# A change to a kernel

A Trainium2 kernel in raw Bass. Each change is traced through the code before it is run; then its result is given, and at the end why.

## The inputs

From the reference program:

~~~python
D_MODEL = 2048
BATCH = 1
SEQ = 256
DEPTH = 1
DEC_BATCH = 8
DEC_SEQ = 1
PAST_LEN = 2048
PAGE_SIZE = 128
N_HEADS = 8
HEAD_DIM = 64
V_DIM = 2 * HEAD_DIM
ATTN_QK_WIDTH = N_HEADS * 2 * HEAD_DIM
ATTN_V_WIDTH = N_HEADS * V_DIM
SSM_WIDTH = D_MODEL // 2
SSM_GROUP = 16
N_GROUPS = SSM_WIDTH // SSM_GROUP
STATE_DIM = 64
D_FF = 5504
CONV_W = 3
NUM_BUCKETS = 32
MAX_EXACT = NUM_BUCKETS // 2
MAX_DISTANCE = 128
Q_BLOCK = 128
LN_EPS = 1e-5
NEG_INF = -1e30
Q_END = ATTN_QK_WIDTH
K_END = 2 * ATTN_QK_WIDTH
V_END = K_END + ATTN_V_WIDTH
U_END = V_END + SSM_WIDTH
GA_END = U_END + D_MODEL
IN_WIDTH = GA_END + D_MODEL
kernel_name = 'diffattn_s5_gated_convffn_deepnorm_step'
~~~

The reference program's inputs, by name, type and shape:

~~~text
x_prompt: float32 [1, 256, 2048]
x_sample: float32 [8, 1, 2048]
cache_k: float32 [1, 160, 128, 8, 2, 64]
cache_v: float32 [1, 160, 128, 8, 128]
state_ssm_re: float32 [1, 8, 64, 64]
state_ssm_im: float32 [1, 8, 64, 64]
state_conv: float32 [1, 8, 2, 11008]
page_table: int32 [8, 16]
rel_bias: float32 [32, 8]
w_in: float32 [1, 2048, 8192]
lambda_q1: float32 [1, 64]
lambda_k1: float32 [1, 64]
lambda_q2: float32 [1, 64]
lambda_k2: float32 [1, 64]
subln_g: float32 [1, 128]
ssm_a_re: float32 [1, 64, 64]
ssm_a_im: float32 [1, 64, 64]
ssm_log_dt: float32 [1, 64]
ssm_b_re: float32 [1, 64, 64, 16]
ssm_b_im: float32 [1, 64, 64, 16]
ssm_c_re: float32 [1, 64, 16, 64]
ssm_c_im: float32 [1, 64, 16, 64]
ssm_d: float32 [1, 1024]
w_glu: float32 [1, 1024, 1024]
w_proj_attn: float32 [1, 1024, 2048]
w_proj_ssm: float32 [1, 1024, 2048]
w_out: float32 [1, 2048, 2048]
ln1_g: float32 [1, 2048]
ln1_b: float32 [1, 2048]
w_up: float32 [1, 2048, 11008]
conv_w: float32 [1, 3, 11008]
conv_b: float32 [1, 11008]
w_down: float32 [1, 5504, 2048]
ln2_g: float32 [1, 2048]
ln2_b: float32 [1, 2048]
~~~

## The kernel

This version passes the check below. Parts that the changes do not touch are left out, as marked.

~~~python
from contextlib import ExitStack
import numpy as np
import concourse.bass as bass
from concourse import mybir
ALU = mybir.AluOpType
ACT = mybir.ActivationFunctionType
AX = mybir.AxisListType
F32 = mybir.dt.float32
I32 = mybir.dt.int32
F32R = mybir.dt.float32r
P = 128
D = 2048
T = 256
B = 8
N = T + B
# ... lines 16 to 22 left out
S = 64
# ... lines 24 to 64 left out
def wait(eng, sem, value):
    if isinstance(value, int) and value <= 0:
        return
    eng.wait_ge(sem, value)
# ... lines 69 to 71 left out
    def did(self, ins):
        ins.then_inc(self.sem, 1)
        self.n += 1
        return self.n
    def wait(self, n=None):
        wait(self.eng, self.sem, self.base + (self.n if n is None else n))
# ... lines 78 to 116 left out
PROJ, OUT = PROJ0 + KT, PROJ0 + 2 * KT
UP = OUT + 2 * FT
LN_BASE = (KT, 2 * KT + 2 * FT)
SPLIT_UP, SPLIT_DOWN = OUT - PROJ0, UP - PROJ0
def build(nc, a, out, scratch):
    with ExitStack() as ctx:
# ... lines 123 to 134 left out
        ones = sb("ones", P)
# ... lines 136 to 151 left out
        NW = N + 2
        gy_hi, gy_lo = overlay(("skip_x_and_hidden", KT * N + 6 * N), ("scaled_sums_hi", KT * NW), ("scaled_sums_lo", KT * NW))
# ... lines 154 to 169 left out
        BIAS = 23936
        bias = [work[:, BIAS + 256 * j:BIAS + 256 * (j + 1)] for j in range(2)]
# ... lines 172 to 177 left out
        o_rows, times, q_rows, xf = cut(256), cut(T), cut(P), cut(2 * PAIRS)
        cut = cutter(work, 21760, 23936)
        score = [cut(288) for _ in range(2)] + [work[:, 12384:12672]]
        s_sb, ax0, sums, w_new = cut(768), cut(512), cut(256), cut(64)
        qk_new, qk_smp = work[:, 19584:19648], work[:, 19648:19712]
        cut = cutter(work, 26048, 26936)
        v_t, v_rows, k_rows = [cut(T), work[:, BIAS + 1536:BIAS + 1792]], cut(T), cut(T)
        cut = cutter(work, 39384, 41496)
        tab = [cut(768) for _ in range(2)]
        p_diff_t = cut(384)
        cut = cutter(work, 41496, 42000)
        bias_pg, new_sc, v_smp = cut(256), cut(P), cut(64)
        cut = cutter(late_par, 0, 1784)
        rot, x_st, scan_par = cut(512), [cut(512) for _ in range(2)], cut(7 * PAIRS)
        cut = cutter(work, 4224, 12672)
        c_rows, b_work, b_pad, x0_rows, toep_rows, x0, lam_prod, whole, ax_tmp = (
            cut(2 * HT * P), cut(2048), cut(2048), cut(512), cut(384), cut(512), cut(P), cut(P), cut(512))
        whole = whole.bitcast(I32)
        s5_rows = yg
        x_rows = work[:, 15488:15488 + 3 * D].rearrange("p (c d) -> p c d", c=3)
        table = k_pages[0:NB + 1, 0:OH_COLS]
        xs_new, u_mask, y_mask = work[:, 19712:20224], work[:, 20224:20480], work[:, 20480:20736]
        xf_rows, xs_rows, kvs_rows = work[:, 20736:20992], work[:, 20992:21504], work[:, 21504:21760]
        gelu_t = work[:, 26936:29048]
        sq_prompt = work[:, 23936:25984]
        state_rows, par_rows, ln_rows = (work[:, 35288:37336], work[:, 37336:37848], work[:, 37848:38360])
        sq_sample, root_sample = times[:, 0:64], times[:, 64:128]
        mask4, signs, bias_nw = small[:, 320:324], small[:, 352:368], small[:, 432:496]
        bank = [ctx.enter_context(nc.psum_tensor(f"bank{i}", [P, 512], F32)) for i in range(8)]
        def chunk_weight(g, k, m):
            first = g % SLOTS * KT * P + (k * len(CHUNKS[g][0]) + m) * P
            return ring[:, first:first + P]
        def slot3(j, k0, k1):
            return ring[:, (j * KT + k0) * P:(j * KT + k1) * P].rearrange("p (k m) -> p k m", m=P)
        def rounded(t, k, width=N):
            return t[:, k * width:(k + 1) * width].bitcast(F32R)
        def weight(t, m, k):
            return rounded(t, (m % 2) * KT + k, P)
        def xtile(k):
            return xt[:, k * N:(k + 1) * N]
        def page(ring4, n):
            return ring4[:, n % 4 * KW:(n % 4 + 1) * KW]
        def key_page(n):
            j = n % K_PLACES
            return k_more if j == 4 else k_pages[:, j * KW:(j + 1) * KW]
        def half_page(n):
            return key_page(n // 2)[:, n % 2 * KW // 2:(n % 2 + 1) * KW // 2]
        def head_of(t, h, width=N):
            return t[:, h * N:h * N + width]
        x3 = xt.rearrange("p (k n) -> p k n", n=N)
        att3 = att.rearrange("p (h n) -> p h n", h=H)
        k_all3 = k_all.rearrange("p (h n) -> p h n", h=H)
        u3 = yg.rearrange("p (t n) -> p t n", t=HT)
        MT = mats.rearrange("p (t c) -> p t c", t=HT)
        fcut = cutter(late, 0, 2144)
        acc = [fcut(N) for _ in range(4)]
        th = [fcut(N) for _ in range(2)]
        up10 = fcut(2 * 10 * UP_PAIRS)
        up_rows = fcut(P)[0:2 * 10 * UP_PAIRS]
        lcut = cutter(work, 23936, 26048)
        one = [lcut(N) for _ in range(7)]
        std_sb, sum_y, sum_sq, mean_y, mean_sq = zip(one[:5], (acc[0], acc[1], acc[2], th[1], acc[3]))
        sq_y = one[5:7], [acc[3], th[0]]
# ... lines 241 to 246 stand in the diff
        y_packed = work[:, 34232:34360]
        std_packed = work[:, 34360:34360 + 4 * B]
        new_stats, stats = norm_stats[:, 0:P], norm_stats[:, N:2 * N]
        Y_CHUNKS = [(0, 0, 2), (0, 1, 3), (0, 2, 4), (1, 0, 1), (0, 3, 0), (1, 1, 7), (2, None, 6), (1, 2, 2), (1, 3, 3)]
        def sems(*names):
            return [sem(n) for n in names]
        wh_ready, wh_used, wl_ready, hn_ready = sems("weights_hi_ready", "weights_hi_used", "weights_lo_ready",
                                                     "h_unsplit_ready")
        ring_in = sems(*(f"weights_in{j}" for j in range(SLOTS)))
        k_in = sems(*(f"k_in{j}" for j in range(K_PLACES)))
        v_in = sems(*(f"v_in{j}" for j in range(4)))
        qb_in = sems("q_broadcast_in0", "q_broadcast_in1")
        xs_in, tab_in, par_in, lam_in, st_in = sems("x_in", "table_in", "params_in", "lambda_in", "state_in")
        rows_in, b_in, c_in, x0_in, page_in = sems("scan_rows_in", "b_in", "c_in", "x0_in", "pages_in")
        toep_out, q_out = sems("toeplitz_out", "q_rows_out")
        toep_in = sems("toeplitz_in0", "toeplitz_in1")
        k_stored, v_stored, out_stored, upr_stored, y_stored = sems(
            "k_stored", "v_stored", "out_stored", "up_rows_stored", "y_stored")
        rel_ready, const_ready, mt_zero, bpad_zero, times_ready = sems(
            "rel_ready", "constants_ready", "matrices_zeroed", "b_padding_zeroed", "times_ready")
        tr, tr_used = sems("setup_transposed", "setup_copied")
        x_piece = sems(*(f"x_piece_in{j}" for j in range(4)))
        x_act, x_dve = sems("x_copied_by_act", "x_copied_by_dve")
        s5_tr, s5_used, s5_act, s5_dve = sems("s5_transposed", "s5_copied", "s5_act_steps", "s5_dve_steps")
        lam_exp, acc_zero = sems("lambda_exp", "pv_sums_zeroed")
        pool_c, dve_c, act_c = sems("pool_chain", "dve_chain", "act_chain")
        slot_done, z_read, zv_read = sems("m_tiles_done", "m_tiles_read_by_act", "m_tiles_read_by_dve")
        mail, mail_read = sems("mail_ready", "mail_read")
        sc_half, sc_done, sc_read, exp_done, pd_ready = sems("scores_half_done", "scores_done", "scores_read", "exp_done", "p_diff_ready")
        tv_ready, tf_ready, tab_ready, b_done, xs_ready, c_done, xf_read, y_ready = sems(
            "turns_ready", "fractions_ready", "rotation_ready", "bu_done", "states_ready", "y_sums_done",
            "final_states_read", "y_ready")
        um_ready, bs_done, xn_ready, cs_done, cs_read, ys_ready = sems(
            "masked_u_ready", "sample_bu_done", "sample_states_ready", "sample_y_done", "sample_y_read", "sample_y_ready")
        qk_ready, smp_ready = sems("new_products_ready", "sample_columns_ready")
        kq_ready, k_free = sems("kq_ready", "k_pages_reduced")
        smax_ready, gmax_ready, ssub_ready, sexp_ready, lsum_ready, v_used = sems(
            "page_max_ready", "global_max_ready", "shifted_ready", "sample_exp_ready", "page_sum_ready", "v_pages_used")
        w_ready, o_copied = sems("map_weights_ready", "sample_pv_copied")
        gelu_act, gelu_dve = sems("gelu_act", "gelu_dve")
        sq_ready, ms_done, root_ready, att_ready, glu_t, ssm_ready, merged_ready, r_ready = sems(
            "squares_ready", "mean_squares", "roots_ready", "att_ready", "glu_tanh", "ssm_ready", "merged_ready",
            "residual_ready")
        late_tr, late_read = sems("late_params_transposed", "late_params_copied")
        first_mean, shifted, sq_done, sq_used, sum_ready, first_centred = sems(
            "first_tile_mean", "shifted_tiles", "shifted_squares", "squares_added", "sum_ready",
            "first_tiles_centred")
# ... lines 294 to 301 stand in the diff
            "statistics_rounded", "statistics_ready", "deviations_transposed")
        packed, stats_zero, new_ready = sems("sample_columns_packed", "sample_statistics_zeroed", "sample_statistics_ready")
        upt_done, upt_read, yt_done, yt_act, yt_dve = sems(
            "up_rows_transposed", "up_rows_copied", "y_transposed", "y_copied_by_act", "y_copied_by_dve")
        block = ctx.enter_context(nc.Block())
        def weights_of(what):
            kind, i = what
            if kind == "glu":
                return w_glu, i * P
            return w_in, {"q": 0, "k": SW, "v": 2 * SW, "u": 3 * SW, "g": 4 * SW}[kind] + i * P
        def load_weights(eng, g):
            group, c = CHUNKS[g]
            w, col = weights_of(group[0])
            width, rows, j = P * len(group), KT * P // len(group), g % SLOTS
            eng.dma_start(ring[:, j * KT * P:(j + 1) * KT * P].rearrange("p (k m) -> p k m", m=width),
                          w[c * rows:(c + 1) * rows, col:col + width].rearrange("(k p) m -> p k m", p=P)
                          ).then_inc(ring_in[j], 16)
        @block.sync
        def _(sp):
            def load_slot(n, j, *parts, split=False):
                if split:
                    sp.wait_ge(wl_ready, n - SLOTS - PROJ0 + 1)
                else:
                    sp.wait_ge(slot_done, FREED_BY[len(CHUNKS) - SLOTS + j] + 1)
                k0 = 0
                for w, rows, col in parts:
                    src = w[0:rows, bass.ds(col, P)].rearrange("(k p) m -> p k m", p=P)
                    sp.dma_start(slot3(j, k0, k0 + rows // P), src).then_inc(ring_in[j], 16)
                    k0 += rows // P
            def load_x(j):
                cols = slice(j * 4 * P, (j + 1) * 4 * P)
                sp.dma_start(x_rows[:, 0:2, cols], a["x_prompt"][0].rearrange("(c p) d -> p c d", p=P)[:, :, cols]
                             ).then_inc(x_piece[j], 16)
            load_x(0)
            sp.dma_start(x_rows[0:B, 2, :], a["x_sample"].rearrange("b o d -> (b o) d")).then_inc(xs_in, 16)
            load_x(1)
            load_weights(sp, 0)
            load_x(2)
            load_x(3)
            load_weights(sp, 1)
            for n, name in enumerate(("ssm_a_re", "ssm_a_im")):
                sp.dma_start(s5_rows[0:PAIRS, n * P:(n + 1) * P],
                             a[name][0].rearrange("(q g) s -> q (g s)", g=2)).then_inc(rows_in, 16)
            sp.dma_start(small[0:PAIRS, 0:2],
                         a["ssm_log_dt"].rearrange("o (q g) -> (o q) g", g=2)).then_inc(rows_in, 16)
            sp.dma_start(table, a["buckets"]).then_inc(tab_in, 16)
            sp.wait_ge(rel_ready, 1)
            sp.dma_start(small[0:NB, 32:32 + H], a["rel_bias"]).then_inc(tab_in, 16)
            sp.dma_start(page_no[0:1, :], a["page_table"].rearrange("(o b) g -> o (b g)", o=1)).then_inc(page_in, 16)
            load_weights(sp, 2)
            load_weights(sp, 3)
            for n, name in enumerate(("ssm_c_re", "ssm_c_im")):
                rows = c_rows[:, n * 1024:(n + 1) * 1024].rearrange("p (t e s) -> p t e s", t=HT, e=2)
                src = a[name][0].rearrange("(t g) c s -> (g c) t s", t=HT)
                for e in range(2):
                    sp.dma_start(rows[:, :, e, :], src).then_inc(c_in, 16)
            for n, name in enumerate(("ssm_b_re", "ssm_b_im")):
                sp.dma_start(b_work[:, n * 512:(n + 1) * 512].rearrange("p (q c) -> p q c", c=C),
                             a[name][0].rearrange("(q g) s c -> (g s) q c", g=2)).then_inc(b_in, 16)
            for r, name in enumerate(("state_ssm_re", "state_ssm_im")):
                for h in range(2):
                    sp.dma_start(x0_rows[:, (2 * r + h) * P:(2 * r + h + 1) * P],
                                 a[name][0, 4 * h:4 * h + 4].rearrange("b (q g) s -> (b q) (g s)", g=2)
# ... lines 365 to 375 left out
            def load_bias(h):
                wait(sp, sc_read, 2 * (h - 1))
                sp.dma_start(bias[h % 2], bass.AP(scratch.tensor, TOEP_AT + 384 * h, [[1, P], [1, 256]])
# ... lines 379 to 486 left out
            def load_up(i, pairs):
                for q in range(pairs):
                    for v in range(2):
                        load_slot(OUT + 12 * i + 2 * q + v, (2 * q + v) % SLOTS,
# ... lines 491 to 533 left out
        def _(pool):
# ... lines 535 to 540 left out
            for tensor, value in ((ones[:, :], 1.0), (mean_w[:, :], 1.0 / D), (v_mean_w[:, :], 1.0 / P),
# ... lines 542 to 585 left out
            def centre(k):
                if k < KT:
                    centred[k] = ch.did(pool.tensor_tensor(xtile(k), xtile(k), mean_y[0], ALU.add))
            def divide(k):
# ... lines 590 to 593 left out
                pool.tensor_tensor(xtile(k), xtile(k), std_sb[0], ALU.mult).then_inc(norm_ready, 1)
# ... lines 595 to 600 left out
            pool.wait_ge(gy_ready, KT + 1)
            centre(4)
            centre(5)
            pool.wait_ge(rstd_ready, 1)
# ... lines 605 to 621 left out
            pool.tensor_copy(std_packed.rearrange("p (g b) -> p g b", g=4), std_sb[1][:, T:N].unsqueeze(1).to_broadcast([P, 4, B])
# ... lines 623 to 628 left out
        def _(pe):
# ... lines 630 to 633 left out
            for _ in range(WARM):
                pe.matmul(bank[7][:, 0:P], ones[:, :], ones[:, :], start=True, stop=True)
# ... lines 636 to 664 left out
            def z_group(group, at={}):
                n, tiles = SLOT[group[0]], y_tiles if group[0][0] == "glu" else x_tiles
                per, step, done = KT // len(group), len(tiles) // 4, 0
                for c in range(len(tiles) // per):
                    g = CHUNK[group[0], c]
                    pe.wait_ge(ring_in[g % SLOTS], 16 * (g // SLOTS + 1))
                    for m in range(len(group)):
                        if c == 0:
                            wait(pe, z_read, n + m - 1)
                        for k in range(c * per, (c + 1) * per):
                            last = pe.matmul(bank[(n + m) % 2][:, 0:N], chunk_weight(g, k - c * per, m), tiles[k],
                                             start=(k == 0), stop=(k == len(tiles) - 1))
                            if k == len(tiles) - 1:
                                last.then_inc(slot_done, 1)
# ... lines 679 to 805 left out
            def global_max(b):
                post(("max", b))
                pe.wait_ge(gmax_ready, b + 1)
                pe.matmul(bank[2][:, 0:16], ones[0:16, :], small[0:16, 528:544], start=True, stop=True).then_inc(mail, 1)
            def denominators(b):
                post(("sums", b))
                pe.wait_ge(lsum_ready, b + 1)
                pe.matmul(bank[2][:, 0:32], ones[:, :], score[b % 3][:, 256:288], start=True, stop=True).then_inc(mail, 1)
# ... lines 814 to 842 left out
            def new_scores():
                post(("new_scores", 0))
                pe.wait_ge(qk_ready, 1)
                for j in range(2):
                    rows = slice(64 * j, 64 * j + 64)
                    last = pe.matmul(bank[2 + 2 * j][:, 0:64], ones[rows, :], qk_new[rows, :], start=True, stop=True)
# ... lines 849 to 973 left out
            def products(m, off, sums, width=N, between=None):
# ... lines 975 to 989 left out
                last.then_inc(slot_done, 1)
# ... lines 991 to 1009 left out
            def statistics(ln):
                pe.wait_ge(sum_ready, ln + 1)
                pe.matmul(bank[7][:, 0:N], mean_w[:, :], sum_y[ln], start=True, stop=False)
# ... lines 1013 to 1017 left out
                pe.matmul(bank[5][:, 0:N], mean_w[:, :], sq_y[ln][1], start=False, stop=True).then_inc(var_done, 1)
# ... lines 1019 to 1030 left out
            gy_parts = [[rounded(t, k, NW) for k in range(KT)] for t in (gy_hi, gy_lo)]
            for t in range(2 * UP_PAIRS):
                pe.wait_ge(zv_read, 2 * KT + max(0, t - 3) - (t == 0))
                products(SPLIT_UP + t, t, [(bank[t % 4], 0, *gy_parts, True, True,
                                            (lambda k: (gy_ready, k + 2)) if t == 0 else None)],
                         NW, (lambda: statistics(0)) if t == 0 else None)
# ... lines 1037 to 1086 left out
            for c in range(2):
                transpose(bank[5][:, c * P:(c + 1) * P], std_sb[1][:, c * P:(c + 1) * P])
# ... lines 1089 to 1098 left out
        def _(act):
            ch = Chain(act, act_c)
            def copy(dst, src, scale=1.0):
                return act.activation(dst, src, ACT.Copy, scale=scale)
            def row(k):
                return s5_rows[0:PAIRS, k * P:(k + 1) * P]
            for k in range(1, KT, 2):
                act.wait_ge(tr, k + 1)
                copy(xtile(k), bank[(2, 3, 6, 7)[k % 4]][:, 0:N]).then_inc(x_act, 1)
# ... lines 1108 to 1113 left out
            act.activation(row(6), row(10), ACT.Sin, scale=TWO_PI_DOWN).then_inc(s5_act, 1)
            act.activation(row(7), row(5), ACT.Sin, scale=-TWO_PI_DOWN, bias=small[0:PAIRS, 4:5]).then_inc(s5_act, 1)
            def evict(what):
# ... lines 1117 to 1119 left out
                act.wait_ge(slot_done, n + 1)
                if kind == "q":
                    copy(head_of(att, i), src).then_inc(z_read, 1)
                elif kind == "k":
                    copy(head_of(k_all, i), src).then_inc(z_read, 1)
                elif kind == "u":
                    copy(head_of(yg, i), src).then_inc(z_read, 1)
                elif kind == "v":
                    wait(act, mail, MAIL["v_rows", i - 2] + 1 if i > 1 else 0)
                    copy(v_smp[:, 8 * i:8 * i + 8], src[:, T:N])
                    copy(v_t[i % 2], src[:, 0:T]).then_inc(z_read, 1)
                elif kind == "g":
                    act.activation(gate[:, i * N:(i + 1) * N], src, ACT.Tanh, scale=0.5).then_inc(z_read, 1)
                else:
                    act.activation(glu[:, i * N:(i + 1) * N], src, ACT.Tanh, scale=0.25).then_inc(z_read, 1)
# ... lines 1135 to 1143 left out
            def setup_copy(n, dst, src):
                act.wait_ge(tr, KT + n + 1)
                copy(dst, src).then_inc(tr_used, 1)
            def turns(n):
# ... lines 1148 to 1150 left out
                act.activation(tab[n % 2][:, 0:256], times, ACT.Identity, scale=scan_par[:, PAIRS + n:PAIRS + n + 1]
                               ).then_inc(tv_ready, 1)
            def rotation(n):
# ... lines 1154 to 1156 left out
                ch.did(act.activation(neg_sin, sin, ACT.Sin, scale=-TWO_PI_DOWN))
                ch.wait()
                act.activation(cos, cos, ACT.Sin, scale=-TWO_PI_DOWN, bias=small[:, 4:5])
                act.activation(sin, sin, ACT.Sin, scale=TWO_PI_DOWN).then_inc(tab_ready, 1)
            def final_states(n):
                act.wait_ge(xs_ready, n + 1)
                copy(xf.rearrange("p (r q) -> p r q", r=2)[:, :, n],
                     x_st[n % 2].rearrange("p (r n) -> p r n", r=2)[:, :, T - 1]).then_inc(xf_read, 1)
            def exps(h, blk):
                act.wait_ge(sc_read, 2 * h + (1 if blk else 2))
                first, width = (0, T) if blk else (512, P)
                for j in range(2):
                    k = 2 * (1 - blk) + j
                    cols = s_sb[:, first + j * width:first + (j + 1) * width]
                    last = act.activation(cols, cols, ACT.Exp, bias=small[:, 420 + k:421 + k],
# ... lines 1172 to 1176 left out
            def key_rows(h):
                take(("k_rows", h))
                wait(act, k_stored, 16 * h)
                copy(k_rows, bank[2][:, 0:T]).then_inc(mail_read, 1)
            def value_rows(h):
                take(("v_rows", h))
                wait(act, v_stored, 16 * h)
                copy(v_rows, bank[2][:, 0:T]).then_inc(mail_read, 1)
            def p_diff_copy(h):
                take(("p_diff", h))
                copy(p_diff_t, bank[2][:, 0:384]).then_inc(mail_read, 1)
            def attention(h):
                take(("attention", h))
                copy(head_of(att, h, T), bank[2][:, 0:T]).then_inc(mail_read, 1)
            def sums_copy(b):
                take(("sums", b))
                copy(sums[:, 32 * b:32 * b + 32], bank[2][:, 0:32]).then_inc(mail_read, 1)
            def combined(b):
                take(("combine", b))
                copy(att3[:, :, T + b].rearrange("p (g e) -> p e g", e=2),
                     bank[2][:, 0:8].rearrange("p (e g) -> p e g", e=2)).then_inc(mail_read, 1)
            def copy_sums(b):
                act.wait_ge(v_used, PAGES * (b + 1))
                wait(act, mail, MAIL["combine", b - 1] + 1 if b else 0)
                copy(o_rows, bank[5][:, 0:2 * P]).then_inc(o_copied, 1)
# ... lines 1202 to 1205 left out
            for first, end in ((0, PAGES - 1), (PAGES - 1, PAGES)):
                far = bank[5][:, (first > 0) * H:(first > 0) * H + H]
                last = copy(bias_pg[:, first * 16:end * 16].rearrange("p (g h j) -> p g h j", h=H, j=2),
# ... lines 1209 to 1219 left out
            copy(qk_smp.rearrange("p (h b) -> p h b", h=H), att3[:, :, T:N]).then_inc(smp_ready, 1)
# ... lines 1221 to 1224 left out
            copy(q_rows[0:64, :], bank[2][0:64, 0:P], HD ** -0.5).then_inc(mail_read, 1)
# ... lines 1226 to 1247 left out
            copy(qk_smp.rearrange("p (h b) -> p h b", h=H), k_all3[:, :, T:N]).then_inc(smp_ready, 1)
# ... lines 1249 to 1251 left out
            for j in range(2):
                last = copy(new_sc.rearrange("p (b h j) -> p j h b", h=H, j=2)[:, j],
# ... lines 1254 to 1308 left out
            act.activation(gelu_t, gelu_t, ACT.Tanh, scale=0.7978845608028654).then_inc(gelu_act, 1)
# ... lines 1310 to 1327 left out
            for c, at in enumerate((3, 4, 6, 7)):
                act.wait_ge(ms_done, c + 1)
                act.activation(sq_prompt[:, c * 512:(c + 1) * 512], bank[at][:, :], ACT.Sqrt,
                               bias=small[:, 5:6]).then_inc(root_ready, 1)
# ... lines 1332 to 1334 left out
            for n, at in enumerate((4, 6, 7)):
                act.wait_ge(late_tr, n + 1)
                copy(conv_state[:, 10 * FT * n:10 * FT * (n + 1)], bank[at][:, 0:10 * FT])
            act.wait_ge(late_tr, 4)
            copy(late_par[:, 2 * FT * 2 * B:2 * FT * (2 * B + 4) + 4 * KT], bank[3][:, 0:8 * FT + 4 * KT])
            copy(conv_state[:, 30 * FT:32 * FT], bank[3][:, 8 * FT + 4 * KT:10 * FT + 4 * KT]).then_inc(late_read, 1)
            take(("kv_sample", 0))
            copy(kvs_rows[0:64, :], bank[2][0:64, 0:T]).then_inc(mail_read, 1)
# ... lines 1343 to 1346 left out
            act.activation(root_sample, bank[5][:, 0:H * B], ACT.Sqrt, bias=small[:, 5:6]).then_inc(root_ready, 1)
            take(("prompt_states", 0))
            copy(xf_rows[0:PAIRS, :], bank[2][0:PAIRS, 0:2 * P]).then_inc(mail_read, 1)
            evict(("g", 30))
            take(("sample_states", 0))
            copy(xs_rows, bank[2][:, :]).then_inc(mail_read, 1)
            def high(g, off, branch=False, k_tiles=KT):
                g, j = g + off // SLOTS, off % SLOTS
                base = 16 * (len(CHUNKS) // SLOTS)
                act.wait_ge(ring_in[j], (g + 1) * 32 + base if branch else (g + 1) * 16 + base + 16 * 4)
                wait(act, wh_used, 4 * g + j - 1)
                wait(act, wl_ready, 4 * g + j - 1)
                act.activation(w_hi[:, (j % 2) * KT * P:(j % 2) * KT * P + k_tiles * P].bitcast(F32R),
                               slot3(j, 0, k_tiles).rearrange("p k m -> p (k m)"), ACT.Copy).then_inc(wh_ready, 1)
            high(0, 0, True)
            evict(("g", 31))
            high(0, 1, True)
            def square(ln, n):
                act.wait_ge(*((zv_read, LN_BASE[ln] + n + 1) if n > 1 else (shifted, 2 * ln + n + 1)))
                wait(act, sq_used, (KT - 2) * ln + max(1, n - 2) if n > 1 else 0)
                act.activation(sq_y[ln][n % 2], xtile(n), ACT.Square).then_inc(sq_done, 1)
            def scaled_sum(n):
                act.wait_ge(gy_ready, 1)
                act.activation(gy_hi[:, n * NW:n * NW + N].bitcast(F32R), xtile(n), ACT.Identity, scale=ln_par[:, n:n + 1],
                               bias=zero).then_inc(gh_ready, 1)
            def deviation(ln):
                act.wait_ge(mean_done, ln + 1)
                act.wait_ge(sq_used, (KT - 2) * (ln + 1))
                act.activation(mean_sq[ln], bank[7][:, 0:N], ACT.Square).then_inc(msq_ready, 1)
                if ln:
                    scaled_y(KT - 1)
                    copy(stats[0:64].bitcast(F32R), bank[7][0:64, 0:N], -1.0).then_inc(stats_hi, 1)
                else:
                    copy(mean_y[ln], bank[7][:, 0:N], -1.0).then_inc(mean_copied, 1)
                act.wait_ge(var_ready, ln + 1)
                act.activation(std_sb[ln], std_sb[ln], ACT.Sqrt, bias=small[:, 6:7]).then_inc(std_ready, 1)
            def scaled(dst, ln, k):
                return act.activation(dst, xtile(k), ACT.Identity, scale=ln_par[:, 32 * ln + k:32 * ln + k + 1],
                                      bias=ln_par[:, 32 * ln + 16 + k:32 * ln + 17 + k])
            for j in range(2, 4):
                high(0, j, True)
            with act.Fori(1, 4) as g:
                for j in range(4):
                    high(g, j, True)
            for n in range(KT + 2):
                high(4 + n // 4, n % 4)
                for t in range(KT):
                    if n == max(1, t) + 2:
                        square(0, t)
                        scaled_sum(t)
            deviation(0)
            h_read = []
            def normalised(k):
                if k < KT:
                    act.wait_ge(norm_ready, k + 1)
                    wait(act, h_ready, k - 3)
                    h_read.append(ch.did(scaled(h_tmp[k % 4], 0, k)))
                if k:
                    ch.wait(h_read[k - 1])
                    scaled(h_hi[:, (k - 1) * N:k * N].bitcast(F32R), 0, k - 1).then_inc(hn_ready, 1)
            def par(w, tile):
                return conv_par[:, bass.ds(w * 2 * FT + tile, 1)]
            def up_rows_copy(i, pairs):
                act.wait_ge(upt_done, i + 1)
                wait(act, upr_stored, 64 * i)
                copy(up_rows[0:20 * pairs], bank[4][0:20 * pairs, 0:P]).then_inc(upt_read, 1)
            first_tails = up10.rearrange("p (v r q) -> p v r q", v=2, q=UP_PAIRS)
            for t in range(2 * UP_PAIRS):
                q, v = t // 2, t % 2
                if v == 0:
# ... lines 1417 to 1429 stand in the diff
                    normalised(2 * (t - 2) + 1)
                if v:
                    act.wait_ge(tap_done, 2 * q + 1)
                    act.activation(th[q % 2], acc[2 * (q % 2)], ACT.Tanh, scale=0.5).then_inc(th_ready, 1)
            def up(i, pairs):
                tails = up10[:, 0:20 * pairs].rearrange("p (v r q) -> p v r q", v=2, q=pairs)
                for q in range(pairs):
                    wait(act, hid_ready, UP_PAIRS * i + q - 1)
                    for v in range(2):
                        t = 2 * q + v
                        tile = UP_PAIRS * i + q + v * FT
                        high(3 * i + 8, t + 2)
                        act.wait_ge(slot_done, OUT + 12 * i + t + 1)
                        act.activation(acc[t % 4], bank[t % 4][:, 0:N], ACT.Identity, scale=par(2, tile), bias=par(3, tile))
                        if t == 0:
                            wait(act, upt_done, i)
                        copy(tails[:, v, :, q], bank[t % 4][:, T - 2:N]).then_inc(tap0, 1)
                    if q == 0:
                        up_rows_copy(i - 1, UP_PAIRS)
                    act.wait_ge(tap_done, 12 * i + 2 * q + 1)
                    act.activation(th[q % 2], acc[2 * (q % 2)], ACT.Tanh, scale=0.5).then_inc(th_ready, 1)
            with act.Fori(1, FT // UP_PAIRS) as i:
                up(i, UP_PAIRS)
            up(FT // UP_PAIRS, 1)
            up_rows_copy(FT // UP_PAIRS, 1)
            first = SPLIT_DOWN // 4
            def high_down(i, o):
                k0, k1 = DOWN_PARTS[o % 3]
                high(3 * i + first, SPLIT_DOWN % 4 + o, k_tiles=k1 - k0)
            def scaled_y(n):
                act.activation(xtile(n), xtile(n), ACT.Identity, scale=ln_par[:, 32 + n:33 + n], bias=zero
                               ).then_inc(yg_ready, 1)
            def split_rows():
                act.wait_ge(rows_in2, 8 * 16)
                for g in range(4):
                    copy(gb_rows[g], raw_rows[g])
                    act.activation(raw_rows[g], raw_rows[g], ACT.Identity, scale=row_marks[:, 1:2], bias=zero
                                   ).then_inc(rows_hi, 1)
            act.activation(small[:, 588:589], small[:, 6:7], ACT.Sqrt)
            for o in range(2, 3 * KT):
                high_down(0, o)
                for n in range(KT - 1):
                    if o == 3 * max(1, n) + 4:
                        square(1, n)
                        if n == 2:
                            scaled_y(0)
                        if n > 1:
                            scaled_y(n - 1)
                        if n == 11:
                            split_rows()
            act.wait_ge(sum_ready, 2)
            scaled_y(KT - 2)
            square(1, KT - 1)
            deviation(1)
            act.wait_ge(std_ready, 2)
            copy(stats[64:P].bitcast(F32R), std_sb[1][64:P]).then_inc(stats_hi, 1)
            act.wait_ge(rstd_ready, 2)
            for n in range(0, len(Y_CHUNKS), 2):
                c, _, b = Y_CHUNKS[n]
                act.wait_ge(yt_done, n + 1)
                rows = slice(0, P if c < 2 else 4 * B)
                act.activation(big[rows, 512 * n:512 * n + 512], bank[b][rows, :], ACT.Identity, scale=rstd_cols[rows, c:c + 1],
                               bias=zero[rows]).then_inc(yt_act, 1)
        @block.vector
        def _(dve):
# ... lines 1495 to 1497 left out
            def link(ins):
                ch.did(ins)
                ch.wait()
# ... lines 1501 to 1816 left out
            def low(m, off, k_tiles=KT):
                dve.wait_ge(wh_ready, m + 1)
                dve.wait_ge(slot_done, PROJ0 + m - 1)
# ... lines 1820 to 1822 left out
            def merge(i):
                for j in range(4):
# ... lines 1825 to 1828 left out
                    dve.wait_ge(slot_done, PROJ0 + n + 1)
# ... lines 1830 to 1833 left out
                    ch.wait(n1)
                    dve.wait_ge(zv_read, n + 1)
                    link(dve.scalar_tensor_tensor(one, two, 0.25, one, ALU.mult, ALU.add))
                    if j == 0:
                        dve.wait_ge(out_stored, 9 * 16)
                    link(dve.tensor_copy(m_hi[:, bass.ds(n * N, N)].bitcast(F32R), one))
                    dve.tensor_tensor(m_lo[:, bass.ds(n * N, N)].bitcast(F32R), one, m_hi[:, bass.ds(n * N, N)],
                                      ALU.subtract).then_inc(merged_ready, 1)
            low(0, 0)
            merge(0)
            with dve.Fori(1, 4) as i:
                ch.enter(i, 1, 12)
                merge(i)
            ch.leave(3)
            def add_square(ln, n):
                dve.wait_ge(sq_used, (KT - 2) * ln + n - 1)
                dve.wait_ge(sq_done, KT * ln + n + 1)
                dve.tensor_tensor(sum_sq[ln], sum_sq[ln], sq_y[ln][n % 2], ALU.add).then_inc(sq_used, 1)
            def low_sum(n):
                dve.wait_ge(gh_ready, n + 1)
                dve.scalar_tensor_tensor(gy_lo[:, n * NW:n * NW + N].bitcast(F32R), xtile(n), ln_par[:, n:n + 1],
                                         gy_hi[:, n * NW:n * NW + N], ALU.mult, ALU.subtract).then_inc(gy_ready, 1)
            def add_tile(ln, n, count):
                tile, c = xtile(n), bank[6][:, 0:N]
                old = h_hi[:, n * N:(n + 1) * N] if ln else tile
                if n > 1:
                    link(dve.scalar_tensor_tensor(tile, old, 2 * ALPHA, c, ALU.mult, ALU.subtract))
                else:
                    link(dve.tensor_scalar(tile, old, 2 * ALPHA, None, ALU.mult))
                if ln:
                    link(dve.scalar_tensor_tensor(tile, h_lo[:, n * N:(n + 1) * N], 2 * ALPHA, tile, ALU.mult, ALU.add))
                if n == 2:
                    dve.wait_ge(sq_done, KT * ln + 2)
                    dve.tensor_tensor(sum_sq[ln], sq_y[ln][0], sq_y[ln][1], ALU.add).then_inc(sq_used, 1)
                    if not ln:
                        low_sum(0)
                        low_sum(1)
                elif n > 2:
                    add_square(ln, n - 1)
                    if not ln:
                        low_sum(n - 1)
                dve.wait_ge(slot_done, count)
                dve.tensor_tensor(tile, tile, bank[n % 2][:, 0:N], ALU.add).then_inc(zv_read, 1)
                dve.wait_ge(zv_read, LN_BASE[ln] + n + 1)
                if n == 1:
                    dve.wait_ge(first_mean, ln + 1)
                    for k in range(2):
                        dve.tensor_tensor(xtile(k), xtile(k), c, ALU.subtract).then_inc(shifted, 1)
                    dve.wait_ge(shifted, 2 * ln + 2)
                    link(dve.tensor_tensor(sum_y[ln], xtile(0), xtile(1), ALU.add))
                elif 1 < n < KT - 2:
                    link(dve.tensor_tensor(sum_y[ln], sum_y[ln], tile, ALU.add))
                elif n == KT - 2:
                    dve.tensor_tensor(sum_y[ln], sum_y[ln], tile, ALU.add).then_inc(sum_ready, 1)
            def deviation(ln):
                dve.wait_ge(var_done, ln + 1)
                dve.wait_ge(msq_ready, ln + 1)
                dve.tensor_tensor(std_sb[ln], bank[5][:, 0:N], mean_sq[ln], ALU.subtract).then_inc(var_ready, 1)
                if not ln:
                    dve.wait_ge(mean_copied, 1)
                    first = x3[:, 0:4, :]
                    dve.tensor_tensor(first, first, mean_y[0].unsqueeze(1).to_broadcast([P, 4, N]), ALU.add
                                      ).then_inc(first_centred, 1)
# ... lines 1897 to 1902 stand in the diff
            link(dve.tensor_reduce(row_marks, ident[:, :].rearrange("p (a b) -> p b a", b=32)[:, 0:2, :], AX.X, ALU.add))
            ch.did(dve.tensor_tensor(row_sign, row_marks[:, 0:1], row_marks[:, 1:2], ALU.subtract))
            link(dve.tensor_copy(gy_cols[0].bitcast(F32R), ln1))
            dve.tensor_tensor(gy_cols[1].bitcast(F32R), ln1, gy_cols[0], ALU.subtract).then_inc(gy_ready, 1)
            for n in range(KT):
                low(KT + n + 1, n + 1)
                add_tile(0, n, PROJ + n + 1)
            low_sum(KT - 1)
            low(SPLIT_UP + 1, 1)
            deviation(0)
            state3 = conv_state.rearrange("p (b i t) -> p t b i", b=B, i=2)
            def taps(i, t, tile):
                y, ps = acc[t % 4], bank[t % 4]
                def par(w):
                    return conv_par[:, bass.ds(w * 2 * FT + tile, 1)]
                def old(i):
                    return state3[:, bass.ds(tile, 1), :, i].rearrange("p o b -> p (o b)")
                dve.wait_ge(tap0, 12 * i + t + 1)
                n1 = ch.did(dve.scalar_tensor_tensor(y[:, 1:T], ps[:, 0:T - 1], par(1), y[:, 1:T], ALU.mult, ALU.add))
                n2 = ch.did(dve.scalar_tensor_tensor(y[:, T:N], old(1), par(1), y[:, T:N], ALU.mult, ALU.add))
                ch.wait(n1)
                dve.scalar_tensor_tensor(y[:, 2:T], ps[:, 0:T - 2], par(0), y[:, 2:T], ALU.mult, ALU.add
                                         ).then_inc(zv_read, 1)
                ch.wait(n2)
                dve.scalar_tensor_tensor(y[:, T:N], old(0), par(0), y[:, T:N], ALU.mult, ALU.add
                                         ).then_inc(tap_done, 1)
            def hidden_pair(i, q):
                dve.wait_ge(th_ready, UP_PAIRS * i + q + 1)
                link(dve.scalar_tensor_tensor(th[q % 2], th[q % 2], 1.0, acc[2 * (q % 2)], ALU.add, ALU.mult))
                dve.wait_ge(tap_done, 12 * i + 2 * q + 2)
                hidden = bass.ds((UP_PAIRS * i + q) * N, N)
                link(dve.tensor_tensor(th[q % 2], th[q % 2], acc[2 * (q % 2) + 1], ALU.mult))
                link(dve.tensor_copy(hid_hi[:, hidden].bitcast(F32R), th[q % 2]))
                dve.tensor_tensor(hid_lo[:, hidden].bitcast(F32R), th[q % 2], hid_hi[:, hidden], ALU.subtract
                                  ).then_inc(hid_ready, 1)
            low(SPLIT_UP + 2, 2)
# ... lines 1939 to 1947 stand in the diff
                if t % 2:
                    hidden_pair(0, t // 2)
            def up(i, pairs):
                for q in range(pairs):
                    for v in range(2):
                        low(SPLIT_UP + 12 * i + 2 * q + v + 1, 2 * q + v + 1)
                        taps(i, 2 * q + v, UP_PAIRS * i + q + v * FT)
                    hidden_pair(i, q)
            with dve.Fori(1, FT // UP_PAIRS) as i:
                ch.enter(i, 1, 7 * UP_PAIRS)
                up(i, UP_PAIRS)
            ch.leave(FT // UP_PAIRS - 1)
            up(FT // UP_PAIRS, 1)
            for n in range(KT):
                for o in range(3 * n + 1, min(3 * n + 4, 3 * KT)):
                    k0, k1 = DOWN_PARTS[o % 3]
                    low(SPLIT_DOWN + o, SPLIT_DOWN + o, k1 - k0)
                add_tile(1, n, UP + 3 * n + 3)
                if n == 12:
                    for g in range(4):
                        dve.wait_ge(rows_hi, g + 1)
                        dve.scalar_tensor_tensor(gb_rows[g], norm_rows[:, 512 * g:512 * g + 512], row_sign, raw_rows[g], ALU.mult, ALU.add
                                                 ).then_inc(rows_ready, 1)
            deviation(1)
            dve.wait_ge(stats_hi, 1)
            dve.scalar_tensor_tensor(stats[32:64].bitcast(F32R), bank[7][32:64, 0:N], -1.0, stats[32:64], ALU.mult, ALU.subtract
                                     ).then_inc(stats_ready, 1)
            dve.wait_ge(stats_hi, 2)
            dve.tensor_tensor(stats[96:P].bitcast(F32R), std_sb[1][96:P], stats[96:P], ALU.subtract).then_inc(stats_ready, 1)
            dve.wait_ge(rstd_tr, 1)
            ch.did(dve.reciprocal(rstd_cols[:, 0:2], bank[5][:, 0:2 * P].rearrange("p (c r) -> p c r", c=2)[:, :, 0]))
            dve.reciprocal(rstd_cols[0:4 * B, 2:3], bank[5][0:4 * B, 2 * P:2 * P + 1]).then_inc(rstd_ready, 1)
            ch.wait()
            dve.wait_ge(rstd_ready, 2)
            for n in range(1, len(Y_CHUNKS), 2):
                c, _, b = Y_CHUNKS[n]
                dve.wait_ge(yt_done, n + 1)
                dve.tensor_scalar(big[:, 512 * n:512 * n + 512], bank[b][:, :], rstd_cols[:, c:c + 1], None, ALU.mult
                                  ).then_inc(yt_dve, 1)
_OUTS = [
    ("y_prompt", (T, D), (1, T, D)),
    ("y_sample", (B, D), (B, 1, D)),
    ("k_prompt", (T, KW), (1, 1, T, H, 2, HD)),
    ("v_prompt", (T, SW), (1, 1, T, H, P)),
    ("ssm_re_prompt", (PAIRS, P), (1, 1, G, S)),
    ("ssm_im_prompt", (PAIRS, P), (1, 1, G, S)),
    ("conv_prompt", (2, 2 * FF), (1, 1, 2, 2 * FF)),
    ("k_sample", (B, KW), (1, B, 1, H, 2, HD)),
    ("v_sample", (B, SW), (1, B, 1, H, P)),
    ("ssm_re_sample", (B * PAIRS, P), (1, B, G, S)),
    ("ssm_im_sample", (B * PAIRS, P), (1, B, G, S)),
    ("conv_sample", (1, B, 2, 2 * FF), (1, B, 2, 2 * FF)),
]
def kernel(**inputs):
    import concourse.bacc as _bacc
    from concourse.bass_utils import run_bass_kernel_spmd as _run
    nc = _bacc.Bacc("TRN2", target_bir_lowering=False, num_devices=1)
    arrays, args, outs = {}, {}, {}
    named = {name: np.ascontiguousarray(array) for name, array in inputs.items()}
    named["buckets"] = bucket_table()
    for name, array in named.items():
        arrays[f"in_{name}"] = array
        args[name] = nc.dram_tensor(f"in_{name}", array.shape, mybir.dt.from_np(array.dtype), kind="ExternalInput").ap()
# ... lines 2011 to 2016 left out
~~~

## The check

Each version is built for the chip and then run in the instruction-level simulator with its race detector on. The run must end, and the outputs must be finite and agree with the reference within bounds. A version can fail by a data race, a semaphore race, a deadlock, NaN or inf, wrong values, a read of memory that it has not written, or a refusal by the build. The simulator fills memory that was never written with NaN and refuses most reads of bytes that still belong to an earlier tile.

## Change 1, to the kernel above

~~~diff
--- before.py
+++ after.py
@@ -241,6 +241,7 @@
         h_tmp = [work[:, 14320 + N * j:14320 + N * (j + 1)] for j in range(4)]
         w_cols = [small[:, 64 + 2 * j:66 + 2 * j] for j in range(2)]
         zero = small[:, 68:69]
+        offset = sq_y[0]
         row_marks, row_sign, rstd_cols = small[:, 70:72], small[:, 72:73], small[:, 76:79]
         raw_rows = [late_par[:, 512 * g:512 * g + 512] for g in range(3)] + [work[:, 41216:41728]]
         gb_rows = [norm_rows[:, 512 * g:512 * g + 512].bitcast(F32R) for g in range(4)]
@@ -294,8 +295,8 @@
         mean_done, msq_ready, mean_copied, var_done, var_ready, std_ready, norm_ready, h_ready = sems(
             "mean_done", "square_of_mean_ready", "mean_copied", "mean_square_done", "var_ready", "std_ready",
             "normalised", "h_ready")
-        gh_ready, gy_ready, rstd_ready, wc_ready, uc_ready = sems(
-            "scaled_hi_ready", "scaled_sums_ready", "reciprocal_ready", "weight_columns_ready", "up_scaled")
+        gh_ready, gy_ready, rstd_ready, wc_ready, uc_ready, sr_ready = sems(
+            "scaled_hi_ready", "scaled_sums_ready", "reciprocal_ready", "weight_columns_ready", "up_scaled", "scaled_mean_ready")
         tap0, tap_done, th_ready, th_used, hid_ready = sems("tap0", "taps_done", "tanh_ready", "tanh_used", "hidden_ready")
         rows_zero, rows_in2, rows_hi, rows_ready, yg_ready, stats_hi, stats_ready, rstd_tr = sems(
             "norm_rows_zeroed", "norm_rows_in", "norm_rows_rounded", "norm_rows_ready", "scaled_y_ready",
@@ -1417,13 +1418,14 @@
                     wait(act, hid_ready, q - 1)
                 high(8, t + 2)
                 act.wait_ge(slot_done, OUT + t + 1)
-                copy(w_cols[v], bank[t % 4][:, N:NW]).then_inc(wc_ready, 1)
+                ch.did(copy(w_cols[v], bank[t % 4][:, N:NW]))
+                if t == 0:
+                    act.wait_ge(sr_ready, 1)
+                ch.wait()
+                act.activation(offset[v], sum_y[0], ACT.Identity, scale=w_cols[v][:, 0:1], bias=w_cols[v][:, 1:2]).then_inc(wc_ready, 1)
                 if 2 <= t <= 10:
                     normalised(2 * (t - 2))
                 act.wait_ge(uc_ready, t + 1)
-                ch.did(act.activation(bank[t % 4][:, 0:N], bank[t % 4][:, 0:N], ACT.Identity, scale=ones[:, 0:1],
-                                      bias=w_cols[v][:, 1:2]))
-                ch.wait()
                 act.activation(acc[t % 4], bank[t % 4][:, 0:N], ACT.Identity, scale=par(2, q + v * FT), bias=par(3, q + v * FT))
                 copy(first_tails[:, v, :, q], bank[t % 4][:, T - 2:N]).then_inc(tap0, 1)
                 if 2 <= t <= 9:
@@ -1897,6 +1899,7 @@
                     dve.wait_ge(std_ready, 1)
                     dve.reciprocal(std_sb[ln], std_sb[ln]).then_inc(rstd_ready, 1)
                     dve.wait_ge(rstd_ready, 1)
+                    dve.tensor_tensor(sum_y[0], mean_y[0], std_sb[0], ALU.mult).then_inc(sr_ready, 1)
             gy_cols = [t[:, :].rearrange("p (k n) -> p n k", n=NW)[:, N:NW, :] for t in (gy_hi, gy_lo)]
             ln1 = ln_par[:, 0:2 * KT].rearrange("p (w k) -> p w k", w=2)
             ch.did(dve.memset(zero, 0.0))
@@ -1939,9 +1942,10 @@
             dve.wait_ge(mean_copied, 1)
             for t in range(2 * UP_PAIRS):
                 raw = bank[t % 4][:, 0:N]
+                dve.wait_ge(slot_done, OUT + t + 1)
+                link(dve.tensor_tensor(raw, raw, std_sb[0], ALU.mult))
                 dve.wait_ge(wc_ready, t + 1)
-                link(dve.scalar_tensor_tensor(raw, mean_y[0], w_cols[t % 2][:, 0:1], raw, ALU.mult, ALU.add))
-                dve.tensor_tensor(raw, raw, std_sb[0], ALU.mult).then_inc(uc_ready, 1)
+                dve.tensor_tensor(raw, raw, offset[t % 2], ALU.add).then_inc(uc_ready, 1)
                 if 0 < t < 2 * UP_PAIRS - 1:
                     low(SPLIT_UP + t + 2, t + 2)
                 taps(0, t, t // 2 + t % 2 * FT)
~~~

### Trace

1. The diff, hunk by hunk.
- Hunk 1: new name `offset = sq_y[0]`, that is `one[5:7]`, two SBUF buffers of N = 264 columns in `work`.
- Hunk 2: new semaphore `sr_ready`.
- Hunk 3 (ACT, first up loop): the copy of `bank[t % 4][:, N:NW]` into `w_cols[v]` now increments `act_c`. A new activation writes `offset[v]` from `sum_y[0]` and increments `wc_ready`. The in-place bias activation on the bank and its `ch.wait()` are removed.
- Hunk 4 (DVE, `deviation(0)`): `sum_y[0] = mean_y[0] * std_sb[0]`, incrementing `sr_ready`.
- Hunk 5 (DVE, first up loop): a new wait on `slot_done`, then `raw *= std_sb[0]`, then the wait on `wc_ready`, then `raw += offset[t % 2]`.

2. Algebra. Before: `((raw + mean_y*w0) * rstd) + w1`. After: `raw*rstd + (mean_y*rstd*w0 + w1)`. `std_sb[0]` holds the reciprocal after `dve.reciprocal(std_sb[ln], std_sb[ln])`. The two forms agree up to rounding.

3. Buffers. The `zip` gives `std_sb[0] = one[0]`, `sum_y[0] = one[1]`, `sum_sq[0] = one[2]`, `mean_y[0] = one[3]`, `mean_sq[0] = one[4]`. `offset` is `one[5]`, `one[6]`. All are distinct. The cut of 7 × 264 = 1848 fits in 26048 − 23936 = 2112.

4. Operand legality. The new activation reads SBUF, with `[P, 1]` fp32 scale and bias from `small`. Each new DVE `tensor_tensor` on `raw` has one PSUM input and one SBUF input, and writes fp32 to PSUM. The Trainium skill, "PSUM — Partial Sum Buffer", allows one PSUM tensor input per VectorE instruction and 4-byte writes. The product in hunk 4 has two SBUF inputs that both start at partition 0. Hunk 2 takes one more semaphore. No refusal follows from these.

5. Is the overwrite of `sum_y[0]` ordered after PE's read? PE reads it in `pe.matmul(bank[7][:, 0:N], mean_w[:, :], sum_y[ln], start=True, stop=False)`. DVE `deviation` starts with `dve.wait_ge(var_done, ln + 1)`, and `var_done` sits on the last matmul of `statistics`. The Trainium skill, "TensorE: Matmul & The Clock Gate", states that matmuls start and end in program order. That wait closes it.

6. Inputs of the product. `mean_y[0]` is written by ACT and is covered by `dve.wait_ge(mean_copied, 1)`. `std_sb[0]` is covered by `dve.wait_ge(rstd_ready, 1)`. ACT reads `sum_y[0]` after `act.wait_ge(sr_ready, 1)` at t = 0, and later trips follow that wait. `sr_ready` has one increment and one wait.

7. Deadlock at t = 0? ACT has finished its `deviation(0)`, including `std_ready`, before the loop. DVE's `deviation(0)` needs only `var_done`, `msq_ready`, `mean_copied`, `std_ready` and its own `rstd_ready`. `sr_ready` therefore arrives without anything from the ACT loop. `wc_ready` comes before `act.wait_ge(uc_ready, t + 1)` on ACT, and so does `high(8, 2)`, whose `wh_ready` DVE's `low(SPLIT_UP + 2, 2)` needs before trip 0; in trip 0 DVE's `uc_ready` then needs `slot_done` and `wc_ready` from the other engines. No cycle.

8. Reuse of `one[5:7]`. Earlier readers are DVE, in `add_tile` at n = 2 and in `add_square(0, n)`, and PE in `statistics(0)`. ACT `deviation` waits `sq_used >= KT - 2`, which covers the DVE adds. PE's last read of `sq_y[0][1]` carries `var_done`. DVE waits on it before `sr_ready`, and ACT waits on `sr_ready` before the first write of `offset`. The chain holds.

9. `offset[v]` across trips. ACT writes `offset[0]` at t = 0, 2, … and `offset[1]` at t = 1, 3, …. DVE's read at trip t increments `uc_ready` to t + 1. ACT waits for that in trip t, before its write at t + 2. The read after write is covered by `wc_ready >= t + 1`.

10. `w_cols[v]` across trips. The copy is followed by `ch.wait()` before the activation uses it as scale and bias. The rewrite at t + 2 follows `uc_ready >= t + 1`, which DVE raises only after `wc_ready >= t + 1`, the completion of the reading activation. Ordered.

11. Removed `ch.wait()`. It ordered the in-place activation against the read into `acc`. Now DVE's add is the last writer of the bank, and `uc_ready` orders it. The count of `ch.did` per trip stays at one plus those of `normalised`. `h_read` stores the returned values, so its waits follow.

12. The new access to `bank[t % 4]`. After the matmuls of trip t, `slot_done` reaches `OUT + t + 1`. Two engines wait on exactly this value:
- ACT: `act.wait_ge(slot_done, OUT + t + 1)`, then `copy(w_cols[v], bank[t % 4][:, N:NW])`, columns 264 to 265.
- DVE: `dve.wait_ge(slot_done, OUT + t + 1)`, then `dve.tensor_tensor(raw, raw, std_sb[0], ALU.mult)`, a read and write of columns 0 to 263.

Both touch the same bank on all 128 partitions. Before the change DVE first touched the bank after `wc_ready >= t + 1`, which the ACT copy raised. Now `dve.wait_ge(wc_ready, t + 1)` stands after the multiply.

13. Does another wait order the pair? At t = 0, ACT runs `high(8, 2)`, waits on `slot_done`, then copies. DVE's last waits before the loop are `low(SPLIT_UP + 2, 2)` with `wh_ready >= m + 1` and `slot_done >= PROJ0 + m - 1`, and `mean_copied`. `wh_ready` can at most show that a `high` is complete, and `high(8, t + 2)` precedes the copy. So DVE learns nothing about the copy of trip 0. In the other direction ACT waits on `sr_ready` after the copy, and that increment precedes the multiply.

14. Middle trip, t = 5, bank 1. DVE's earlier waits in trip 4 are `wc_ready >= 5`, `low(SPLIT_UP + 6, 6)` and `tap0 >= 5`. `tap0 >= 5` is the ACT tail copy of trip 4. The `low` waits on a `high` that ACT issues before its `w_cols` copy of trip 5. ACT has seen `uc_ready >= 5`, from trip 4 only. The copy and the multiply of trip 5 are unordered. On the last trip DVE has no `low` after it and the same waits before it, so the pair is unordered there too.

15. Is a disjoint-column pair a fault? The columns do not overlap: 0:264 against 264:266, both within the 512 fp32 columns of one bank. The Trainium skill, "PSUM — Partial Sum Buffer", states that a ScalarE and a VectorE access to one bank and quadrant at once collide, even on disjoint columns, and that the guard must be by bank. In the passing code the neighbouring bank accesses are chained: the ACT reads follow `uc_ready`, and `taps` follows `tap0`. This new pair has no such link.

16. Forecast. The algebra, buffer reuse, semaphore counts and operands close at the lines quoted. One fault remains, present on every trip from t = 0 and on every schedule, since no semaphore links the pair. It is the ACT read of `bank[t % 4][:, N:NW]` against the DVE read and write of `bank[t % 4][:, 0:N]`. The run is expected to stop with a PSUM bank conflict, reported as a data race. A pass is possible only if the detector compared bytes rather than banks.

Verdict before the run: it fails with a data race (chance of passing: 12 in 100).

### Result

The version failed with a data race.

~~~text
PsumBankConflict: PSUM bank conflict (core 0): DVE READ(bank0) and the earlier Activation READ(bank0) both use PSUM bank 0, partitions 0-31, and nothing orders them: the earlier instruction is Activation instruction #542 and engine DVE is only synchronized with Activation instructions through #541.
Prior Instruction I-13851 : ACT Activation wait:S[m_tiles_done]>=105 out=[dt.float32@small_set+64:[[592, 128], [1, 2]]] in=[dt.float32@bank0_set+264:[[512, 128], [1, 2]], 0, 1, 0] func=ActivationFunctionType.Copy  update:S[act_chain]++1
Current Instruction I-16937 : DVE TensorTensor wait:S[m_tiles_done]>=105 out=[dt.float32@bank0_set:[[512, 128], [1, 264]]] in=[dt.float32@bank0_set:[[512, 128], [1, 264]], dt.float32@work_set+23936:[[42000, 128], [1, 264]]] op=AluOpType.mult  update:S[dve_chain]++1
~~~

## Trying a fix

Steps 12 to 15 found this fault: Activation #542 is the `w_cols[v]` copy from `bank0_set+264`, DVE I-16937 the new multiply on `bank0_set`; both wait only for `m_tiles_done` >= 105, and DVE is synchronized through #541. The multiply needs the copy's completion; the add needs a separate signal for `offset`.

~~~diff
--- before.py
+++ after.py
@@ -296,6 +296,7 @@
             "mean_done", "square_of_mean_ready", "mean_copied", "mean_square_done", "var_ready", "std_ready",
             "normalised", "h_ready")
-        gh_ready, gy_ready, rstd_ready, wc_ready, uc_ready, sr_ready = sems(
-            "scaled_hi_ready", "scaled_sums_ready", "reciprocal_ready", "weight_columns_ready", "up_scaled", "scaled_mean_ready")
+        gh_ready, gy_ready, rstd_ready, wc_ready, uc_ready, sr_ready, offset_ready = sems(
+            "scaled_hi_ready", "scaled_sums_ready", "reciprocal_ready", "weight_columns_ready", "up_scaled", "scaled_mean_ready",
+            "offset_ready")
         tap0, tap_done, th_ready, th_used, hid_ready = sems("tap0", "taps_done", "tanh_ready", "tanh_used", "hidden_ready")
         rows_zero, rows_in2, rows_hi, rows_ready, yg_ready, stats_hi, stats_ready, rstd_tr = sems(
@@ -1419,9 +1420,10 @@
                 high(8, t + 2)
                 act.wait_ge(slot_done, OUT + t + 1)
-                ch.did(copy(w_cols[v], bank[t % 4][:, N:NW]))
+                copy(w_cols[v], bank[t % 4][:, N:NW]).then_inc(wc_ready, 1)
                 if t == 0:
                     act.wait_ge(sr_ready, 1)
-                ch.wait()
-                act.activation(offset[v], sum_y[0], ACT.Identity, scale=w_cols[v][:, 0:1], bias=w_cols[v][:, 1:2]).then_inc(wc_ready, 1)
+                act.wait_ge(wc_ready, t + 1)
+                act.activation(offset[v], sum_y[0], ACT.Identity, scale=w_cols[v][:, 0:1], bias=w_cols[v][:, 1:2]
+                               ).then_inc(offset_ready, 1)
                 if 2 <= t <= 10:
                     normalised(2 * (t - 2))
@@ -1943,7 +1945,7 @@
             for t in range(2 * UP_PAIRS):
                 raw = bank[t % 4][:, 0:N]
-                dve.wait_ge(slot_done, OUT + t + 1)
+                dve.wait_ge(wc_ready, t + 1)
                 link(dve.tensor_tensor(raw, raw, std_sb[0], ALU.mult))
-                dve.wait_ge(wc_ready, t + 1)
+                dve.wait_ge(offset_ready, t + 1)
                 dve.tensor_tensor(raw, raw, offset[t % 2], ALU.add).then_inc(uc_ready, 1)
                 if 0 < t < 2 * UP_PAIRS - 1:
~~~

The copy raises `wc_ready` itself, so the multiply follows both it and, through ACT's `slot_done` wait, the matmuls. `offset_ready` orders the add and, through `uc_ready`, the reuse of `w_cols` and `offset`. ACT waits for its own copy before reading the scale and bias, and no cycle arises. The risks are one more semaphore, fewer `act_c` counts, which `ch.did` tracks, and a left-out user of the `offset` columns. Chance of passing: 85 in 100.

The patched version passed the check.

The run confirms that the copy's own `wc_ready` increment orders the multiply after it, and that the left-out lines tolerate `offset` and the smaller `act_c` count; the patched version was not run on a chip. The patch cures the fault and keeps the precomputed offset. It gives up the overlap of the multiply with the small copy, which the bank rule forbids.

## Why change 1 failed

The rule is in the Trainium skill, "PSUM — Partial Sum Buffer": two engines on one bank and quadrant collide, read against read and on disjoint columns too. Before the change the copy raised `wc_ready`, and DVE waited for it before touching `raw`. A chip would be harmed whenever the two accesses overlap: by that page the run ends with status 1004 and colliding reads can return wrong data (not run on a chip).

The trace in hindsight. The forecast was right; steps 12, 13 and 15 decide the case and hold. The message settles the doubt of step 16: the detector compares banks, not bytes. It covers trip 0 only, so the later trips of step 14 were not shown by a run, though the printed waits support them. Steps 5 and 8 rested partly on left-out lines of `statistics`, and steps 13 and 14 on left-out lines of `low`. The patched version keeps the reuse of `sum_y[0]` and `one[5:7]`, and the simulator accepts it.

To carry over. When a change moves or drops a wait before a VectorE or ScalarE access to PSUM, check that each pair of accesses by the two engines to one bank and quadrant is still ordered by the completion of one of them; a wait of both on the same matmul semaphore does not order them. Disjoint columns of a bank and quadrant do not keep them apart.
